# Transformer block with sparse attention, latent attention, gated merge and FFN

A Trainium2 kernel in Tile, and a series of changes to it. Each change is traced through the code, then its result is given.

The kernel computes one block for 512 tokens of width 1024: modulated norm, input projections, windowed, selected and compressed sparse attention, latent attention, a gated merge, and an FFN. Most float32 matmuls are split into float32r high and low parts whose products TensorE adds up in PSUM, whose pools are `mm` (4 slots), `sc` and `tp` (2 each). Weight chunks pass through the four-slot tags `raw`, `whi` and `wlo` of `wp`, and finished `gates` and `y_nsa` tiles leave through `spill` to DRAM. The fillers are generators (`gates`, `y_nsa`, `mods`, `latent_stats`) that `side` steps by quota while an attention phase or projection is traced. Tile orders data dependences and hands out slots, and `note` adds edges that put a paced filler matmul behind an earlier main PE instruction.

## The inputs

The reference program's inputs, by name, type and shape:

~~~text
x: float32 [1, 512, 1024]
c: float32 [1, 1024]
positions: int32 [1, 512]
ada_w: float32 [1, 1024, 6144]
ada_b: float32 [1, 6144]
norm1_gain: float32 [1, 1024]
w_in: float32 [1, 1024, 4408]
mla_q_a_gain: float32 [1, 768]
mla_w_q_b: float32 [1, 768, 768]
mla_kv_a_gain: float32 [1, 256]
mla_w_kv_b: float32 [1, 256, 1024]
mla_q_gain: float32 [1, 96]
mla_k_gain: float32 [1, 96]
nsa_q_gain: float32 [1, 64]
nsa_kc_gain: float32 [1, 64]
nsa_ks_gain: float32 [1, 64]
nsa_kw_gain: float32 [1, 64]
cmp_pos_k: float32 [1, 32, 64]
cmp_w1_k: float32 [1, 2048, 256]
cmp_w2_k: float32 [1, 256, 64]
cmp_pos_v: float32 [1, 32, 64]
cmp_w1_v: float32 [1, 2048, 256]
cmp_w2_v: float32 [1, 256, 64]
w_o_mla: float32 [1, 512, 1024]
w_o_nsa: float32 [1, 512, 1024]
w_out: float32 [1, 1024, 1024]
norm2_gain: float32 [1, 1024]
ffn_w_gate: float32 [1, 1024, 2816]
ffn_w_up: float32 [1, 1024, 2816]
ffn_w_down: float32 [1, 2816, 1024]
~~~

## The kernel

This version passes the check below. Parts that the changes do not touch are left out, as marked.

~~~python
from contextlib import ExitStack
import numpy as np
import concourse.bass as bass
import concourse.tile as tile
from concourse import mybir
from concourse._compat import with_exitstack
from concourse.masks import make_identity
F32 = mybir.dt.float32
F32R = mybir.dt.float32r
I32 = mybir.dt.int32
BF16 = mybir.dt.bfloat16
AF = mybir.ActivationFunctionType
ALU = mybir.AluOpType
AX = mybir.AxisListType
PSUM = bass.MemoryType.PSUM
DRAM = bass.MemoryType.DRAM
P = 128
S = 512
NT = S // P
D = 1024
KD = D // P
EPS = 1e-6
DIRECT = 3
FETCH_AT = 2
PACE_D = 16
PACE_F = 24
FILL_LEAD = 1
FILL_CUT = 2
YM_AHEAD = 1
PACE_Y = 8
FETCH_AHEAD = 4
EF_POOL = 1
MOD_LAG = 2
D_GATES = 88
E0_GATES = 8
E_GATES = 0
F_FILL = 64
E_MODS = 4
F_MODS = 4
GS_BUFS = 1
Y_MODS = 4
W_MODS = 4
BIG = 1e30
QL = 768
KVL = 256
NH = 8
MQK = 96
SEG_A = 0
SEG_B = 1056
SEG_C = 2360
# ... lines 51 to 55 left out
INV_FREQ = INV_FREQ_32 + INV_FREQ_32[::2]
NF = len(INV_FREQ)
C_WIN = 0
C_CMP = C_WIN + 384
C_FREQ = C_CMP + 128
C_VALID = C_FREQ + NF
C_MASK = C_VALID + 1
C_END = C_MASK + 512
def shape_constants():
    c = np.zeros((P, C_END), np.float32)
    p = np.arange(P)[:, None]
    k = np.arange(P)[None, :]
    c[:, C_MASK + 384 : C_END] = np.where(k <= p, 0.0, BIG)
    c[:, C_WIN : C_WIN + 128] = np.where(k <= p, 0.0, BIG)
    c[:, C_WIN + 256 : C_WIN + 384] = np.where(k > p, 0.0, BIG)
    n = np.arange(32)[None, :]
    for t in range(NT):
        ok = (16 * n + 31 <= 128 * t + p) & (n < 31)
        c[:, C_CMP + 32 * t : C_CMP + 32 * t + 32] = np.where(ok, 0.0, BIG)
    c[:, C_FREQ : C_FREQ + NF] = np.array(INV_FREQ, np.float32)[None, :]
    c[:, C_VALID] = (np.arange(P) >= 31).astype(np.float32)
    return c
def two_pi_parts():
    from fractions import Fraction
    pi = Fraction(3141592653589793238462643383279502884197, 10**39)
    def parts(value, bits, count):
        out = []
        for _ in range(count - 1):
# ... lines 84 to 91 left out
            q = Fraction(v.numerator // v.denominator) * Fraction(2) ** e
            out.append(float(q))
            value -= q
        out.append(float(np.float32(float(value))))
        return out
    big = 2 * pi * 1024
    return float(1 / big), parts(big, 12, 3), float(1 / (2 * pi)), parts(2 * pi, 12, 3)
@with_exitstack
def hybrid_block(ctx, tc, a, out):
    nc = tc.nc
    sp = nc.sync
    class Paced:
        fill = False
        def __init__(self, engine):
            self.engine, self.log, self.pace, self.gate, self.last = engine, [], 0, None, None
        def follow(self, ins, earlier):
            info = mybir.DependencyInfo(mybir.DependencyClass.NoSync, mybir.DependencyReason.DATA)
            tc.add_manual_dep(ins, earlier.name, info, reason="paced")
        def note(self, ins):
            if self.gate is not None:
                self.follow(ins, self.gate)
            if not Paced.fill:
                self.log.append(ins)
            elif len(self.log) >= self.pace > 0:
                self.follow(ins, self.log[-self.pace])
# ... lines 117 to 127 left out
    def f32v(ap):
        return ap.bitcast(F32)
    def hi_of(dst, src, scale=1.0):
        act.activation(out=dst, in_=src, func=AF.Copy, scale=scale)
    def lo_of(dst, src, hi, eng=None):
        (eng or dve).tensor_tensor(out=dst, in0=src, in1=f32v(hi), op=ALU.subtract)
    def scope():
        return ctx.enter_context(ExitStack())
    cst = ctx.enter_context(tc.tile_pool(name="cst", bufs=1))
    wp = ctx.enter_context(tc.tile_pool(name="wp", bufs=4))
    mm = ctx.enter_context(tc.tile_pool(name="mm", bufs=4, space=PSUM))
    sc = ctx.enter_context(tc.tile_pool(name="sc", bufs=2, space=PSUM))
    tp = ctx.enter_context(tc.tile_pool(name="tp", bufs=2, space=PSUM))
    dr = ctx.enter_context(tc.tile_pool(name="dr", bufs=1, space=DRAM))
    ident = cst.tile([P, P], F32, name="ident")
    make_identity(nc, ident)
    ones = cst.tile([P, P], F32, name="ones")
    pool.memset(ones, 1.0)
    warm = cst.tile([P, 1], F32, name="warm")
# ... lines 147 to 149 left out
    hpool = hp.enter_context(tc.tile_pool(name="hpool", bufs=1))
    sp0 = s0.enter_context(tc.tile_pool(name="sp0", bufs=1, reuse_waits="tile"))
    c8 = sp0.tile([8, P], F32, name="c8")
    act.dma_start(out=c8, in_=a["c"].rearrange("o (k p) -> (o k) p", p=P))
    vec = sp0.tile([56, P], F32, name="vec")
    vec2 = cst.tile([50, P], F32, name="vec2")
# ... lines 156 to 161 left out
    for t in range(NT):
        xt = sp0.tile([P, D], F32, name=f"x{t}")
        sp.dma_start(out=xt, in_=a["x"][0, t * P : (t + 1) * P, :])
        x_sb.append(xt)
    pt = tp.tile([P, S], F32, name="pt", tag="tp")
    pe.transpose(pt[:, :8], c8, ident[:8, :8])
    csil = cst.tile([P, 8], F32, name="csil")
    act.activation(out=csil, in_=pt[:, :8], func=AF.Silu)
    cols = cst.tile([P, 56], F32, name="cols")
    pt = tp.tile([P, S], F32, name="pt", tag="tp")
    pe.transpose(pt[:, :56], vec, ident[:56, :56])
    dve.tensor_copy(out=cols, in_=pt[:, :56])
    def rsqrt(dst, src, pool_, tag):
        n = src.shape[-1]
        rows = src.shape[0]
        yi = pool_.tile([P, n], I32, name=f"rq_i_{tag}", tag=f"rq_i{n}", bufs=2)[:rows]
        hx = pool_.tile([P, n], F32, name=f"rq_h_{tag}", tag=f"rq_h{n}", bufs=2)[:rows]
        m = pool_.tile([P, n], F32, name=f"rq_m_{tag}", tag=f"rq_m{n}", bufs=2)[:rows]
# ... lines 180 to 187 left out
    ss = cst.tile([P, NT + 1], F32, name="ss")
    rstd = cst.tile([P, NT], F32, name="rstd")
    def square(e, t, cs, o):
        junk = sp0.tile([P, D], BF16, name=f"junk{t}", tag=f"junk{e}", bufs=1)[:, cs]
# ... lines 192 to 211 left out
    def wchunk(src, parts, n, eng_lo=None, cut=1):
        raw = wp.tile([P, 1024], F32, name="raw", tag="raw")
        rv = raw[:, : parts * n].rearrange("p (a n) -> p a n", a=parts)
        sp.dma_start(out=rv, in_=src)
        h = wp.tile([P, 1024], F32R, name="whi", tag="whi")
        l = wp.tile([P, 1024], F32R, name="wlo", tag="wlo")
# ... lines 218 to 224 left out
    def rows(w, r0, parts, c0, n):
        return w[r0 : r0 + parts * P, c0 : c0 + n].rearrange("(a p) n -> p a n", p=P)
    fill_at = [0, 1]
    def fill_lo():
        fill_at[0] += 1
        return dve if fill_at[0] % fill_at[1] else pool, FILL_CUT
    turn_at = [0]
    def turn_psum(nm):
        turn_at[0] += 1
        if turn_at[0] % 2:
            return tp.tile([P, 4, P], F32, name=nm, tag="tp")
        return sc.tile([P, 4, P], F32, name=nm, tag="sc")
    def run(gen):
        for _ in gen:
            pass
    def steps(gen, n):
        for _ in range(n):
            if next(gen, "end") == "end":
                break
    def later(gen, n):
        Paced.fill = True
        steps(gen, n)
        Paced.fill = False
    def as_filler(gen):
        while True:
            Paced.fill = True
            end = next(gen, "end") == "end"
            Paced.fill = False
            if end:
                return
            yield
    def weave(main, side, n=1, every=1):
        for i, _ in enumerate(main):
            if i % every == every - 1:
                steps(side, n)
    def mix(*pairs):
        todo = [[g, n, 0] for g, n in pairs if n]
        while todo:
# ... lines 263 to 269 left out
        def __init__(self):
            self.jobs = []
        def start(self, total, *quotas):
            self.total, self.at = total, 0
            self.jobs = [[g, q, 0] for g, q in quotas]
# ... lines 275 to 281 left out
    def with_side(gen):
        for _ in gen:
            side.tick()
    def gemm_tok(A, w, kt, c0, n, consume, tag="", eng_lo=None):
        ps = [mm.tile([P, S], F32, name=f"g{tag}{t}", tag="mm") for t in range(NT)]
# ... lines 287 to 300 left out
    def gemm_wide(A, w, kt, c0, na, nb, consume_a, consume_b, hook=None, pair_first=False, eng_lo=None):
        pa = [mm.tile([P, S], F32, name=f"wa{t}", tag="mm") for t in range(NT)]
        pb = [sc.tile([P, 2, 256], F32, name=f"wb{j}", tag="sc") for j in range(2)]
# ... lines 304 to 330 left out
    hT = [(hpool.tile([P, S], F32R, name=f"hTh{k}"), hpool.tile([P, S], F32R, name=f"hTl{k}")) for k in range(KD)]
    modc = cst.tile([P, 6, KD], F32, name="modc")
    def mod_column(k):
        pm = tp.tile([P, S], F32, name="pm", tag="tp")
        terms, accs = [], []
        soft = -1 if k == 0 else 1
        for r0 in range(0, KD, 4):
            raw = sp0.tile([P, 1024], F32, name="araw", tag="araw", bufs=6)
# ... lines 339 to 341 left out
            for r in range(r0, r0 + 4):
# ... lines 343 to 347 left out
                acc = sp0.tile([P, 2 * P], F32, name=f"acc{k}_{r}", tag="acc", bufs=4) if r <= soft or not accs else accs[-1]
# ... lines 349 to 370 left out
    def scale_column(slot, gain):
        o = modc[:, slot, :]
        dve.scalar_tensor_tensor(out=o, in0=o, scalar=1.0, in1=gain, op0=ALU.add, op1=ALU.mult)
    def make_h(k):
        pt = tp.tile([P, S], F32, name=f"px{k}", tag="tp")
# ... lines 376 to 387 left out
        h = sp0.tile([P, S], F32, name=f"h{k}", tag="h", bufs=2)
# ... lines 389 to 400 left out
    def hA(k, t):
        return hT[k][0][:, t * P : (t + 1) * P], hT[k][1][:, t * P : (t + 1) * P]
    w_in = a["w_in"][0]
    tab_st = scope()
    tab = tab_st.enter_context(tc.tile_pool(name="tab", bufs=1, side="right", reuse_waits="tile"))
    zb_st = scope()
    zbp = zb_st.enter_context(tc.tile_pool(name="zbp", bufs=1, side="right", reuse_waits="tile"))
    UQ = [zbp.tile([P, 8, 64], F32, name=f"UQ{t}") for t in range(NT)]
    UK = [zbp.tile([P, 4, 64], F32, name=f"UK{t}") for t in range(NT)]
    ZC = [zbp.tile([P, 2, P], F32, name=f"ZC{t}") for t in range(NT)]
    VS = [[tab.tile([P, 2, P], F32R, name=f"V{j}_{t}") for t in range(NT)] for j in range(2)]
    gn = tab.tile([P, NT, 24], F32, name="gn")
    def stack_v(dst, src):
        hi_of(dst[:, :, 0:64], src)
        lo_of(dst[:, :, 64:128], src, dst[:, :, 0:64])
    def use_q(t, ps):
        act.activation(out=UQ[t].rearrange("p h d -> p (h d)"), in_=ps, func=AF.Copy)
    def use_c(t, ps):
        dve.tensor_copy(out=ZC[t].rearrange("p a b -> p (a b)"), in_=ps)
    def use_s(t, ps):
        act.activation(out=UK[t][:, 0:2, :].rearrange("p h d -> p (h d)"), in_=ps[:, 0:128], func=AF.Copy)
        stack_v(VS[0][t], ps[:, 128:256].rearrange("p (g d) -> p g d", g=2))
# ... lines 423 to 426 left out
    def small_loads():
        kc_t = tab.tile([P, C_MASK], F32, name="consts")
        km_t = cst.tile([P, 512], F32, name="mask")
# ... lines 430 to 434 left out
        posi = cst.tile([P, 5], I32, name="posi")
# ... lines 436 to 446 left out
        g_q = cst.tile([P, 32], F32, name="g_q")
        g_k = cst.tile([P, 32], F32, name="g_k")
        g_n = cst.tile([P, 4, 64], F32, name="g_n")
# ... lines 450 to 457 left out
    cols2 = cst.tile([P, 50], F32, name="cols2")
    pt = tp.tile([P, S], F32, name="pt", tag="tp")
# ... lines 460 to 464 left out
    onp = onp_st.enter_context(tc.tile_pool(name="onp", bufs=1, reuse_waits="tile"))
    za_st = scope()
    zap = za_st.enter_context(tc.tile_pool(name="zap", bufs=1, reuse_waits="tile"))
    cp_st = scope()
    cpp = cp_st.enter_context(tc.tile_pool(name="cpp", bufs=1, side="right", reuse_waits="tile"))
    inv_big, big_parts, inv_2pi, pi_parts = two_pi_parts()
    MAGIC = 12582912.0
    NA = 5 * NF
    posf = cst.tile([P, 5], F32, name="posf")
    dve.tensor_copy(out=posf, in_=posi)
    trig = cpp.tile([P, 4, 5, NF], F32, name="trig", tag="FF", bufs=1)
# ... lines 476 to 492 left out
    sin_t = cst.tile([P, 5, NF], F32, name="sin_t")
    nsin_t = cst.tile([P, 5, NF], F32, name="nsin_t")
# ... lines 495 to 500 left out
    c2m = cst.tile([P, NT, 2, 16], F32, name="c2m")
    c2n = cst.tile([P, 5, 2, 8], F32, name="c2n")
# ... lines 503 to 505 left out
    def rope(eng, x, c2, s, ns, pool_, tag):
        rows_, h, r = x.shape
        hf = r // 2
        B = pool_.tile([P, h, r], F32, name=f"rp_{tag}", tag=f"rp{h}_{r}", bufs=2)[:rows_]
# ... lines 510 to 514 left out
    KW = 1088
    KH = tab.tile([P, 2, KW], F32R, name="KH")
    KL = tab.tile([P, 2, KW], F32R, name="KL")
    QS = tab.tile([P, NH, S], F32R, name="QS")
    VC = tab.tile([32, 2, P], F32R, name="VC")
    KSO, KWO, KCO = 576, 32, (0, 544)
    dve.tensor_scalar(out=g_n[:, 0, :], in0=g_n[:, 0, :], scalar1=-0.125, scalar2=None, op0=ALU.mult)
    def split_dup(src, offs, n):
        for o in offs:
            hi_of(KH[:, :, o : o + n], src)
            lo_of(KL[:, :, o : o + n], src, KH[:, :, o : o + n])
    zA = [zap.tile([P, 1056], F32, name=f"zA{t}") for t in range(NT)]
# ... lines 527 to 538 left out
    FULL = slice(0, P)
    def norm_rows(xs, h, nm):
        ms = cpp.tile([P, NT, h], F32, name=f"ms{nm}")
        rs = cpp.tile([P, NT, h], F32, name=f"rs{nm}")
        for t in range(NT):
            sq = cpp.tile([P, h, 64], F32, name=f"sq{nm}{t}", tag="FF", bufs=1)
# ... lines 545 to 551 left out
    def prep_q():
        for rs in norm_rows(UQ, 8, "q"):
            yield
        for t in range(NT):
# ... lines 556 to 560 left out
            pq = tp.tile([P, 4, P], F32, name=f"pq{t}", tag="tp")
# ... lines 562 to 570 left out
    def prep_k():
        for rs in norm_rows(UK, 4, "k"):
            yield
        for t in range(NT):
# ... lines 575 to 579 left out
            kd = cpp.tile([P, 4, 2, 64], F32, name=f"kd{t}", tag="kd", bufs=1)
# ... lines 581 to 583 left out
            pk = tp.tile([P, 4, P], F32, name=f"pk{t}", tag="tp")
# ... lines 585 to 598 left out
    def compress_blocks(i, nm):
        X2 = cpp.tile([P, 2, 528], F32, name=f"X2_{i}", tag="X2", bufs=1)
        pool.memset(X2[:, :, 511:528], 0.0)
        pt = tp.tile([P, S], F32, name="pt", tag="tp")
# ... lines 603 to 609 left out
        FS = cpp.tile([P, 16, P], F32R, name=f"FS{i}", tag="FS", bufs=1)
        posc = cols2[:, (V_PK, V_PV)[i] : (V_PK, V_PV)[i] + 16]
        for half in range(2):
            hs = slice(8 * half, 8 * half + 8)
            FF = cpp.tile([P, 8, 64], F32, name=f"FF{i}{half}", tag="FF", bufs=1)
# ... lines 615 to 622 left out
    def compress_w1(i, nm):
        FS = cmp_state[i]
        ph = sc.tile([P, S], F32, name="ph", tag="sc") if i else mm.tile([P, S], F32, name="ph", tag="mm")
# ... lines 626 to 633 left out
    def compress_w2(i, nm):
        ph = cmp_state[i]
        hd = cpp.tile([64, 256], F32, name=f"hid{i}", tag="hid", bufs=1)
# ... lines 637 to 640 left out
        pt = tp.tile([P, S], F32, name="pt", tag="tp")
        for j in range(2):
            pe.transpose(pt[:, j * 64 : (j + 1) * 64], hd[:, j * P : (j + 1) * P], ident[:64, :64])
        hidT = cpp.tile([P, 2, 64], F32, name=f"hidT{i}", tag="hidT", bufs=1)
        dve.tensor_copy(out=hidT.rearrange("p a b -> p (a b)"), in_=pt[:, :128])
        w2 = cpp.tile([P, 2, 64], F32, name=f"w2{i}", tag="w2", bufs=1)
        pool.dma_start(out=w2, in_=a[f"cmp_w2_{nm}"][0].rearrange("(j p) d -> p j d", p=P))
        po = tp.tile([P, S], F32, name="po", tag="tp")
# ... lines 649 to 652 left out
    def compress_out(i, nm):
        po = cmp_state[i]
        if i == 0:
            kcr = cpp.tile([64, 1, 64], F32, name="kcr")
            sk = cpp.tile([64, 2], F32, name="sk")
            kcd = cpp.tile([64, 2, 64], F32, name="kcd")
# ... lines 659 to 667 left out
            pt = tp.tile([P, S], F32, name="pt", tag="tp")
            pe.transpose(pt[:, :64], kcd.rearrange("p a b -> p (a b)"), ident[:64, :64])
            split_dup(pt[:, :64].rearrange("p (g n) -> p g n", g=2), KCO, 32)
        else:
            for g in range(2):
                src = po[32 * g : 32 * g + 32, :64]
                hi_of(VC[:, g, 0:64], src)
                vt = cpp.tile([32, 64], F32, name=f"vt{g}", tag="vt", bufs=2)
# ... lines 676 to 683 left out
    def chain(*gens):
        for g in gens:
            yield from g
    st = cst.tile([P, NT, 2], F32, name="st")
    vq = cst.tile([P, NT], F32, name="vq")
    rkv = cst.tile([P, NT], F32, name="rkv")
    skp = cst.tile([P, NT], F32, name="skp")
    kpr = cst.tile([P, NT, 32], F32, name="kpr")
    dve.tensor_scalar(out=g_q, in0=g_q, scalar1=float(np.float32(-(MQK ** -0.5))), scalar2=None, op0=ALU.mult)
    vkv = cst.tile([P, NT], F32, name="vkv")
    rkv2 = cst.tile([P, NT], F32, name="rkv2")
    def tables_m(t):
        return c2m[:, t, :, :].rearrange("p a b -> p (a b)"), sin_t[:, t, 0:16], nsin_t[:, t, 0:16]
    def latent_stats(pool_):
        for t in range(NT):
            jk = pool_.tile([P, QL], BF16, name="jk", tag="s2", bufs=8)
            act.activation(out=jk, in_=zA[t][:, 0:QL], func=AF.Square, accum_out=st[:, t, 0:1])
            act.activation(out=jk[:, :KVL], in_=zA[t][:, QL : QL + KVL], func=AF.Square, accum_out=st[:, t, 1:2])
            act.activation(out=jk[:, :32], in_=zA[t][:, QL + KVL : 1056], func=AF.Square, accum_out=skp[:, t : t + 1])
            dve.tensor_tensor(out=kpr[:, t, :], in0=zA[t][:, QL + KVL : 1056], in1=g_k, op=ALU.mult)
            rope(pool, kpr[:, t : t + 1, :], *tables_m(t), pool_, f"kp{t}")
            yield
        dve.tensor_scalar(out=vq, in0=st[:, :, 0], scalar1=EPS / QL, scalar2=EPS * EPS, op0=ALU.mult, op1=ALU.add)
        dve.tensor_scalar(out=vkv, in0=st[:, :, 1], scalar1=1.0 / KVL, scalar2=EPS, op0=ALU.mult, op1=ALU.add)
        rsqrt(rkv, vkv, cst, "kv")
        dve.tensor_tensor(out=rkv2, in0=rkv, in1=rkv, op=ALU.mult)
        dve.tensor_scalar(out=rkv2, in0=rkv2, scalar1=1.0 / MQK, scalar2=None, op0=ALU.mult)
        dve.tensor_scalar(out=skp, in0=skp, scalar1=1.0 / MQK, scalar2=EPS, op0=ALU.mult, op1=ALU.add)
        yield
    segb2 = gemm_wide(hA, w_in, KD, SEG_B + 768, 280, 256, use_w, use_s, pair_first=True)
    pq, pk = prep_q(), prep_k()
    K, V = (0, "k"), (1, "v")
# ... lines 716 to 723 left out
    spilled = [dr.tile([4, P, S], F32, name=f"spill{i}") for i in range(6)]
    def turned_mm(ps, cols, A, h, l, first, last):
        for i, o in enumerate(ps):
            c = slice(cols + i * P, cols + (i + 1) * P)
            pe.matmul(o, h[:, c], A[0], start=first, stop=False)
            pe.matmul(o, h[:, c], A[1], start=False, stop=False)
            pe.matmul(o, l[:, c], A[0], start=False, stop=last)
    spill_src = {}
    def spill(ps, at):
        if "pool" in spill_src:
            gs = spill_src["pool"].tile([P, S], F32, name="gs", tag="gs", bufs=spill_src["bufs"])
        else:
            gs = wp.tile([P, 1024], F32, name="gs", tag="raw")[:, :S]
        act.activation(out=gs, in_=ps, func=AF.Copy)
        sp.dma_start(out=spilled[at // 4][at % 4], in_=gs)
    def ahead(jobs, lead=1, eng=lambda: ()):
        ready = [wchunk(*job, *eng()) for job in jobs[:lead]]
        for i in range(len(jobs)):
            if i + lead < len(jobs):
                ready.append(wchunk(*jobs[i + lead], *eng()))
            yield ready.pop(0)
    def gates():
        jobs = [(rows(w_in, 0, KD, SEG_C + c, P), KD, P) for c in range(0, 2 * D, P)]
        for i, (h, l) in enumerate(ahead(jobs, FILL_LEAD, fill_lo)):
            ps = mm.tile([P, S], F32, name="gp", tag="mm")
            for k in range(KD):
# ... lines 750 to 752 left out
                yield
    def y_nsa():
        jobs = [(rows(a["w_o_nsa"][0], 0, 4, c, 256), 4, 256) for c in range(0, D, 256)]
        for i, (h, l) in enumerate(ahead(jobs, FILL_LEAD, fill_lo)):
            for j in range(2):
                ps = mm.tile([P, S], F32, name="yn", tag="mm")
                for k in range(4):
                    turned_mm([ps], j * P, (on_h[k], on_l[k]), h[:, k, :], l[:, k, :], k == 0, k == 3)
                    if k == 3:
                        spill(ps, 16 + 2 * i + j)
                    yield
    strip_src = {}
    def strip():
        if "pool" in strip_src:
            return strip_src["pool"].tile([P, 1024], F32, name="strip", tag="strip", bufs=1)
        return wp.tile([P, 1024], F32, name="raw", tag="raw")
    mods_done = set()
    def mods():
# ... lines 771 to 775 left out
        def finish(acc, m, slot, hf):
            pm = tp.tile([P, S], F32, name="pm", tag="tp")
# ... lines 778 to 783 left out
        def finish_row(acc, m, slot, hf):
            if hf == 0:
                gt[slot] = mcp.tile([P, D], F32, name=f"gt{slot}", tag="gt", bufs=1)
            o = gt[slot][:, hf * S : (hf + 1) * S]
            sp.dma_start(out=o, in_=a["ada_b"][:, m * D + hf * S : m * D + (hf + 1) * S].broadcast_to([P, S]))
            pm = tp.tile([P, S], F32, name="pm", tag="tp")
            pe.matmul(pm, ones, acc, start=True, stop=True)
            dve.tensor_tensor(out=o, in0=pm, in1=o, op=ALU.add)
        for m, slot in ((2, 4), (3, 2), (4, 3), (5, 5)):
            done = finish if slot < 4 else finish_row
            for hf in range(2):
                acc = mcp.tile([P, S], F32, name="macc", tag="macc", bufs=2)
                for r0 in range(0, KD, 2):
# ... lines 797 to 807 left out
                    yield
                late.append((done, acc, m, slot, hf))
        yield
        yield
# ... lines 812 to 814 left out
    def need_mod(slot):
        while (slot, 1) not in mods_done:
            steps(mods_gen, 1)
    gates_gen = gates()
    yn_gen = y_nsa()
    mods_gen = mods()
    on_h = [onp.tile([P, S], F32R, name=f"onh{j}") for j in range(4)]
    on_l = [onp.tile([P, S], F32R, name=f"onl{j}") for j in range(4)]
    def nsa_scores(nat, t, g, state):
        nw = min(t + 1, 3)
        sm = nat.tile([P, 4, 3], F32, name="sm", tag="sm")
        cm = nat.tile([P, 4, 32], F32, name="cm", tag="cm")
        sel, win = [], []
        nk = P * (t + 1)
        wo, co = KWO + P * (3 - t), KCO[0] if t == 3 else KCO[1]
        lo_c = min(wo, co)
        wn = P * nw + 32
        state[:] = [sel, win, cm]
        for r in range(4):
            h = 4 * g + r
            q = QS[:, h, t * P : (t + 1) * P]
            pw = sc.tile([P, S], F32, name="pw", tag="sc")
            pe.matmul(pw[:, :wn], q, KH[:, g, lo_c : lo_c + wn], start=True, stop=False)
            pe.matmul(pw[:, :wn], q, KL[:, g, lo_c : lo_c + wn], start=False, stop=True)
            s2 = nat.tile([P, 384], F32, name="s2", tag="s2", bufs=8)
            mn = nat.tile([P, 2], F32, name="mn", tag="mn", bufs=4)
            wv = pw[:, wo - lo_c : wo - lo_c + P * nw]
            dve.tensor_tensor(out=cm[:, r, :], in0=pw[:, co - lo_c : co - lo_c + 32],
                              in1=kc_t[:, C_CMP + 32 * t : C_CMP + 32 * t + 32], op=ALU.add)
            dve.tensor_tensor_reduce(out=s2[:, : P * nw], in0=wv, in1=kc_t[:, C_WIN : C_WIN + P * nw],
                                     scale=1.0, scalar=3e38, op0=ALU.add, op1=ALU.min, accum_out=mn[:, 1:2])
            act.activation(out=s2[:, : P * nw], in_=s2[:, : P * nw], func=AF.Exp, scale=-1.0, bias=mn[:, 1:2], accum_out=sm[:, r, 2:3])
            win.append(s2)
            ps = sc.tile([P, S], F32, name="ps", tag="sc")
            pe.matmul(ps[:, :nk], q, KH[:, g, KSO : KSO + nk], start=True, stop=False)
            pe.matmul(ps[:, :nk], q, KL[:, g, KSO : KSO + nk], start=False, stop=True)
            s1 = nat.tile([P, S], F32, name="s1", tag="s1", bufs=8)
            dve.tensor_tensor_reduce(out=s1[:, :nk], in0=ps[:, :nk], in1=km_t[:, 512 - nk : 512],
                                     scale=1.0, scalar=3e38, op0=ALU.add, op1=ALU.min, accum_out=mn[:, 0:1])
            act.activation(out=s1[:, :nk], in_=s1[:, :nk], func=AF.Exp, scale=-1.0, bias=mn[:, 0:1], accum_out=sm[:, r, 1:2])
            sel.append(s1)
            yield
        mc = nat.tile([P, 4], F32, name="mc", tag="mc")
        dve.tensor_reduce(out=mc, in_=cm, axis=AX.X, op=ALU.min)
        dve.tensor_tensor(out=cm, in0=cm, in1=mc.unsqueeze(2).broadcast_to([P, 4, 32]), op=ALU.subtract)
        act.activation(out=cm, in_=cm, func=AF.Exp, scale=-1.0)
        dve.tensor_reduce(out=sm[:, :, 0], in_=cm, axis=AX.X, op=ALU.add)
        dve.reciprocal(out=sm, in_=sm)
        dve.tensor_tensor(out=sm, in0=sm, in1=gn[:, t, 12 * g : 12 * g + 12].rearrange("p (r b) -> p r b", b=3), op=ALU.mult)
        dve.tensor_tensor(out=cm, in0=cm, in1=sm[:, :, 0:1].broadcast_to([P, 4, 32]), op=ALU.mult)
        for r in range(4):
            pool.tensor_scalar(out=sel[r][:, :nk], in0=sel[r][:, :nk], scalar1=sm[:, r, 1:2], scalar2=1.0, op0=ALU.mult, op1=ALU.mult)
            dve.tensor_scalar(out=win[r][:, : P * nw], in0=win[r][:, : P * nw], scalar1=sm[:, r, 2:3], scalar2=None, op0=ALU.mult)
        yield
    def nsa_values(nat, t, g, state):
        nw = min(t + 1, 3)
        sel, win, cm = state
        av = mm.tile([P, S], F32, name="av", tag="mm")
        blocks = [(32, cm, None, VC[:, g, :])]
        blocks += [(P, win, i, VS[1][t - i][:, g, :]) for i in range(nw)]
        blocks += [(P, sel, j, VS[0][j][:, g, :]) for j in range(t + 1)]
        for bi, (kk, src, j, v) in enumerate(blocks):
            pt = tp.tile([P, 4, P], F32, name="pt", tag="tp")
            for r in range(4):
                s_ap = src[:, r, :] if j is None else src[r][:, j * P : (j + 1) * P]
                pe.transpose(pt[:kk, r, :], s_ap, ident)
            pt = pt[:kk].rearrange("p a b -> p (a b)")
            phi = nat.tile([P, S], F32R, name="phi", tag="phi", bufs=2)[:kk]
            plo = nat.tile([P, S], F32R, name="plo", tag="plo", bufs=2)[:kk]
            hi_of(phi, pt)
            lo_of(plo, pt, phi)
            pe.matmul(av, v, phi, start=(bi == 0), stop=False)
            pe.matmul(av, v, plo, start=False, stop=(bi == len(blocks) - 1))
            yield
        avv = av.rearrange("p (a two b) -> p a two b", a=2, two=2)
        of = nat.tile([P, 2, P], F32, name="of", tag="of", bufs=1)
        tcol = slice(t * P, (t + 1) * P)
        for par in range(2):
            top = slice(64 * par, 64 * par + 64)
            bot = slice(64 * (1 - par), 64 * (1 - par) + 64)
            act.activation(out=of[top, :, :], in_=avv[bot, :, par, :], func=AF.Copy)
            dve.tensor_tensor(out=of[top, :, :], in0=of[top, :, :], in1=avv[top, :, par, :], op=ALU.add)
        for j in range(2):
            hi_of(on_h[2 * g + j][:, tcol], of[:, j, :])
            lo_of(on_l[2 * g + j][:, tcol], of[:, j, :], on_h[2 * g + j][:, tcol], pool)
        yield
    with tc.tile_pool(name="nat", bufs=2, side="right", reuse_waits="tile") as nat:
        pe.pace = PACE_D
        spill_src.update(pool=nat, bufs=2)
        units = [(t, g) for t in range(NT) for g in range(2)]
        states = [[] for _ in units]
        nb = lambda u: 1 + units[u][0] + 1 + min(units[u][0] + 1, 3) + 1
        stats = latent_stats(nat)
        side.start(5 * len(units) + sum(nb(u) for u in range(len(units))), (gates_gen, D_GATES), (stats, 8))
        with_side(nsa_scores(nat, *units[0], states[0]))
        for u in range(len(units)):
            pairs = [(nsa_values(nat, *units[u], states[u]), nb(u))]
            if u + 1 < len(units):
                pairs.append((nsa_scores(nat, *units[u + 1], states[u + 1]), 5))
            with_side(mix(*pairs))
    nsa_last = pe.log[-1]
    spill_src.clear()
# ... lines 917 to 920 left out
    mcp = mc_st.enter_context(tc.tile_pool(name="mcp", bufs=1, side="right", reuse_waits="tile"))
    mt_st = scope()
    mt = mt_st.enter_context(tc.tile_pool(name="mt", bufs=1, side="right", reuse_waits="tile"))
    qn = [mt.tile([P, NH, MQK], F32, name=f"qn{t}") for t in range(NT)]
    kn = [mt.tile([P, NH, MQK], F32, name=f"kn{t}") for t in range(NT)]
    VM = [mt.tile([P, NH, P], F32R, name=f"VM{t}") for t in range(NT)]
    with tc.tile_pool(name="mp", bufs=1, side="right", reuse_waits="tile") as mp:
        cT = [None] * 8
        def latent_cols(*ks):
            for k in ks:
# ... lines 931 to 935 left out
                ch = mp.tile([P, S], F32R, name=f"cTh{k}")
                cl = mp.tile([P, S], F32R, name=f"cTl{k}")
# ... lines 938 to 942 left out
        pe.gate = nsa_last
        later(gates_gen, E0_GATES)
        pe.gate = None
        q_cols = latent_cols(*range(6))
        def sel_ct(off):
            return lambda k, t: (cT[off + k][0][:, t * P : (t + 1) * P], cT[off + k][1][:, t * P : (t + 1) * P])
        msq = mt.tile([P, 2, NT, 4], F32, name="msq")
        msk = mp.tile([P, 2, NT, 4], F32, name="msk")
        rsq = mt.tile([P, 2, NT, 4], F32, name="rsq")
        rsk = mp.tile([P, 2, NT, 4], F32, name="rsk")
        def each_t(v, n):
            return v.unsqueeze(2).broadcast_to([P, NT, n])
        def flat(v):
            return v.rearrange("p t h -> p (t h)")
        def use_q(c):
            hs = slice(4 * c, 4 * c + 4)
            def f(t, ps):
                pv = ps.rearrange("p (h d) -> p h d", h=4)
                jq = mp.tile([P, 4, MQK], F32, name="jq", tag="jq", bufs=2)
# ... lines 962 to 966 left out
            return f
        def norm_q(c):
            hs = slice(4 * c, 4 * c + 4)
            dve.scalar_tensor_tensor(out=msq[:, c], in0=msq[:, c], scalar=1.0 / MQK, in1=each_t(vq, 4), op0=ALU.mult, op1=ALU.add)
            rsqrt(flat(rsq[:, c]), flat(msq[:, c]), mt, f"q{c}")
            yield
            for u in range(NT):
                dve.tensor_tensor(out=qn[u][:, hs, :], in0=qn[u][:, hs, :],
                                  in1=rsq[:, c, u, :].unsqueeze(2).broadcast_to([P, 4, MQK]), op=ALU.mult)
                yield
        def use_kv(c):
            hs = slice(4 * c, 4 * c + 4)
            def f(t, ps):
                pv = ps.rearrange("p (h d) -> p h d", h=4)
                jq = mp.tile([P, 4, MQK], F32, name="jq", tag="jq", bufs=2)
# ... lines 982 to 999 left out
            return f
        side.start(2 * 7 + 2 * 8, (gates_gen, E_GATES), (mods_gen, E_MODS))
        for c in range(2):
            with_side(mix((gemm_tok(sel_ct(6), a["mla_w_kv_b"][0], 2, 512 * c, 512, use_kv(c), tag=f"k{c}"), 5), (part(q_cols, 3), 3)))
        za_st.close()
        qk_st = scope()
        qkp = qk_st.enter_context(tc.tile_pool(name="qkp", bufs=2, reuse_waits="tile"))
        for c in range(2):
            with_side(gemm_tok(sel_ct(0), a["mla_w_q_b"][0], 6, 384 * c, 384, use_q(c), tag=f"q{c}"))
            if c == 0:
                run(norm_q(0))
    omp_st = scope()
    omp = omp_st.enter_context(tc.tile_pool(name="omp", bufs=1, reuse_waits="tile"))
    om_h = [omp.tile([P, S], F32R, name=f"omh{j}") for j in range(4)]
    om_l = [omp.tile([P, S], F32R, name=f"oml{j}") for j in range(4)]
    def mla_heads(mat, h, qk):
        for nm, src, gc in (("q", qn, V_GQ), ("k", kn, V_GK)):
            gcol = cols2[:MQK, gc : gc + 1]
            pt = mm.tile([P, S], F32, name="pt", tag="mm")
            for t in range(NT):
                pe.transpose(pt[:MQK, t * P : (t + 1) * P], src[t][:, h, :], ident)
            th = qkp.tile([P, S], F32R, name=f"{nm}h", tag=f"{nm}h")[:MQK]
            tl = qkp.tile([P, S], F32R, name=f"{nm}l", tag=f"{nm}l")[:MQK]
# ... lines 1023 to 1026 left out
    def mla_scores(mat, h, qk, sl):
        qh, ql, kh, kl = qk
        sm = mat.tile([P, NT], F32, name="sm", tag="sm")
        mn = mat.tile([P, NT], F32, name="mn", tag="mn")
        for t in range(NT):
            nk = P * (t + 1)
            tcol = slice(t * P, (t + 1) * P)
            ps = sc.tile([P, S], F32, name="ps", tag="sc")
            pe.matmul(ps[:, :nk], qh[:, tcol], kh[:, :nk], start=True, stop=False)
            pe.matmul(ps[:, :nk], qh[:, tcol], kl[:, :nk], start=False, stop=False)
            pe.matmul(ps[:, :nk], ql[:, tcol], kh[:, :nk], start=False, stop=True)
            s1 = mat.tile([P, nk], F32, name="s1", tag=f"s{t}")
            dve.tensor_tensor_reduce(out=s1, in0=ps[:, :nk], in1=km_t[:, 512 - nk : 512],
                                     scale=1.0, scalar=3e38, op0=ALU.add, op1=ALU.min, accum_out=mn[:, t : t + 1])
            act.activation(out=s1, in_=s1, func=AF.Exp, scale=-1.0, bias=mn[:, t : t + 1], accum_out=sm[:, t : t + 1])
            sl.append(s1)
            yield
        dve.reciprocal(out=sm, in_=sm)
        for t in range(NT):
            e = pool if t == 3 else dve
            e.tensor_scalar(out=sl[t], in0=sl[t], scalar1=sm[:, t : t + 1], scalar2=1.0, op0=ALU.mult, op1=ALU.mult)
        yield
    ofs = {}
    def mla_values(mat, h, sl):
        av = mm.tile([P, S], F32, name="av", tag="mm")
        for j in range(NT):
            pt = tp.tile([P, S], F32, name="pt", tag="tp")
            for t in range(j, NT):
                pe.transpose(pt[:, t * P : (t + 1) * P], sl[t][:, j * P : (j + 1) * P], ident)
            w = slice(j * P, S)
            phi = mat.tile([P, S], F32R, name="phi", tag="phi")
            plo = mat.tile([P, S], F32R, name="plo", tag="plo")
            hi_of(phi[:, w], pt[:, w])
            lo_of(plo[:, w], pt[:, w], phi[:, w])
            pe.matmul(av[:, w], VM[j][:, h, :], phi[:, w], start=(j == 0), stop=False)
            pe.matmul(av[:, w], VM[j][:, h, :], plo[:, w], start=False, stop=(j == NT - 1))
            yield
        par = h % 2
        top = slice(64 * par, 64 * par + 64)
        bot = slice(64 * (1 - par), 64 * (1 - par) + 64)
        if par == 0:
            ofs[0] = mat.tile([P, S], F32, name="of", tag="of", bufs=1)
        of = ofs[0]
        act.activation(out=of[top, :], in_=av[bot, :], func=AF.Copy)
        dve.tensor_tensor(out=of[top, :], in0=of[top, :], in1=av[top, :], op=ALU.add)
        if par == 1:
            hi_of(om_h[h // 2], of)
            lo_of(om_l[h // 2], of, om_h[h // 2], pool)
        yield
    ym_chunks = []
    def y_mla(c):
        if not ym_chunks:
            ym_chunks.extend([None] * 4)
        for i in range(c, min(c + 1 + YM_AHEAD, 4)):
            if ym_chunks[i] is None:
                ym_chunks[i] = wchunk(rows(a["w_o_mla"][0], 0, 4, 256 * i, 256), 4, 256)
        h, l = ym_chunks[c]
        ps = [mm.tile([P, S], F32, name=f"gym{c}", tag="mm") for _ in range(2)]
# ... lines 1085 to 1099 left out
    with tc.tile_pool(name="mat", bufs=2, side="right", reuse_waits="tile") as mat:
# ... lines 1101 to 1103 left out
        sl = [[] for _ in range(NH)]
        side.start(12 * NH, (chain(gates_gen, yn_gen), F_FILL), (mods_gen, F_MODS))
        with_side(mla_heads(mat, 0, qk[0]))
        with_side(mix((mla_scores(mat, 0, qk[0], sl[0]), 5), (mla_heads(mat, 1, qk[1]), 2)))
        for h in range(NH):
            pairs = [(mla_values(mat, h, sl[h]), 5)]
            if h == 0:
                pairs.append((as_filler(norm_q(1)), 5))
            if h + 1 < NH:
                pairs.append((mla_scores(mat, h + 1, qk[h + 1], sl[h + 1]), 5))
            if h + 2 < NH:
                pairs.append((mla_heads(mat, h + 2, qk[h + 2]), 2))
            if h == NH - 1:
                y_gen = y_mla(0)
                pe.pace = PACE_Y
                pairs.append((as_filler(part(y_gen, 3)), 3))
            with_side(mix(*pairs))
        mla_last = pe.log[-1]
        pe.pace = 0
        run(gates_gen)
        run(yn_gen)
    pe.gate = mla_last
    mt_st.close()
    mg_st = scope()
    mgp = mg_st.enter_context(tc.tile_pool(name="mgp", bufs=1, side="right", reuse_waits="tile"))
    mTh = mgp.tile([P, KD, S], F32R, name="mTh")
    mTl = mgp.tile([P, KD, S], F32R, name="mTl")
    gx_st = scope()
    gxp = gx_st.enter_context(tc.tile_pool(name="gxp", bufs=1, side="right", reuse_waits="tile"))
    gl = {}
    def fetch(k):
        c, j = k // 4, k % 4
        load = []
        for b, tag in enumerate(("gm", "gs", "yn")):
            gx = gxp.tile([P, S], F32, name=tag, tag=tag, bufs=4)
            sp.dma_start(out=gx, in_=spilled[2 * b + c][j])
            if b < 2:
                act.activation(out=gx, in_=gx, func=AF.Sigmoid)
            load.append(gx)
        pool.tensor_tensor(out=load[2], in0=load[2], in1=load[1], op=ALU.mult)
        gl[k] = load[0], load[2]
    for k in range(FETCH_AHEAD):
        fetch(k)
    ys = chain(y_gen, *[y_mla(c) for c in range(1, 4)])
    run(mix((ys, 24), (as_filler(part(mods_gen, 2 * Y_MODS)), 2 * Y_MODS)))
    gx_st.close()
    omp_st.close()
# ... lines 1151 to 1153 left out
    x2p = ctx.enter_context(tc.tile_pool(name="x2p", bufs=1, reuse_waits="tile"))
    x2 = [x2p.tile([P, D], F32, name=f"x2_{t}") for t in range(NT)]
    h2T = [(x2p.tile([P, S], F32R, name=f"h2h{k}"), x2p.tile([P, S], F32R, name=f"h2l{k}")) for k in range(KD)]
    midp = ctx.enter_context(tc.tile_pool(name="midp", bufs=4, reuse_waits="tile"))
    h2f = [midp.tile([P, 2, S], F32, name=f"h2f{j}", tag="mh") for j in range(4)]
# ... lines 1159 to 1161 left out
    hp2 = hp2_st.enter_context(tc.tile_pool(name="hp2", bufs=1, side="right", reuse_waits="tile"))
    s2 = hp2.tile([P, 2, NT], F32, name="ss2")
    r2 = hp2.tile([P, NT], F32, name="r2")
    def use_o(c):
        cs = slice(c * S, (c + 1) * S)
        def f(t, ps):
            tm = hp2.tile([P, S], F32, name="tm", tag="tm", bufs=2)
            dve.tensor_tensor(out=tm, in0=ps, in1=gt[4][:, cs], op=ALU.mult)
            dve.tensor_tensor(out=x2[t][:, cs], in0=x2[t][:, cs], in1=tm, op=ALU.add)
            junk = hp2.tile([P, S], BF16, name="junk", tag="junk", bufs=2)
            act.activation(out=junk, in_=x2[t][:, cs], func=AF.Square, accum_out=s2[:, c, t : t + 1])
        return f
    def mA(k, t):
        return mTh[:, k, t * P : (t + 1) * P], mTl[:, k, t * P : (t + 1) * P]
    def out_pairs():
        wt = {}
        use = use_o(1)
        for q in range(2):
            ps = {t: mm.tile([P, S], F32, name=f"wo{t}", tag="mm") for t in (2 * q, 2 * q + 1)}
# ... lines 1181 to 1195 left out
    def make_h2(q):
# ... lines 1197 to 1203 left out
        xs = [hp2.tile([P, D], F32, name="xs", tag="xs", bufs=4) for _ in range(2)]
# ... lines 1205 to 1210 left out
        for k0 in range(0, KD, 2):
            pt = tp.tile([P, 2, 2, P], F32, name="pt", tag="tp")
# ... lines 1213 to 1232 left out
    GU = (("g", wg), ("u", wu))
    def gu_psum():
        return {(nm, i): mm.tile([P, S], F32, name=f"f{nm}{i}", tag="mm") for nm in "gu" for i in range(2)}
# ... lines 1236 to 1245 left out
    def finish_mid(f0, sg, up=None):
        mh = midp.tile([P, 2, S], F32R, name="mh", tag="mh")
        ml = fp.tile([P, 2, S], F32R, name="ml", tag="ml", bufs=4)
# ... lines 1249 to 1255 left out
    def gu_finish(f0, ps):
        sg = fp.tile([P, 2, S], F32, name="sg", tag="sg", bufs=2)
# ... lines 1258 to 1261 left out
    LO, HI = slice(0, 256), slice(256, 512)
    FA, FB = slice(0, P), slice(P, 2 * P)
# ... lines 1264 to 1267 left out
    def h2_sums():
        def both(nm):
            return [h2s.tile([P, 4, 256], F32R, name=f"{nm}{e}") for e in "hl"]
# ... lines 1271 to 1285 left out
    def weight_sums(w, f0):
        raw = []
        for hf in range(2):
            r = wp.tile([P, 1024], F32, name="raw", tag="raw").rearrange("p (a n) -> p a n", a=4)
            sp.dma_start(out=r, in_=rows(w, hf * S, 4, f0 * P, 256))
            raw.append(r)
        def slot(v=None):
            h, l = (wp.tile([P, 1024], F32R, name=nm, tag=nm).rearrange("p (a n) -> p a n", a=4) for nm in ("whi", "wlo"))
            return h, l
        pick = lambda sl, c: [v[:, :, c] for v in sl]
        a11, a21, a12, a22 = raw[0][:, :, FA], raw[0][:, :, FB], raw[1][:, :, FA], raw[1][:, :, FB]
        s3 = fp.tile([P, 4, P], F32, name="s3", tag="s3", bufs=1)
        s24 = fp.tile([P, 4, 256], F32, name="s24", tag="s24", bufs=1)
# ... lines 1299 to 1313 left out
    def seven_products(w, f0):
        W = weight_sums(w, f0)
        X, Y = (mm.tile([P, 2, 256], F32, name=nm, tag="mm") for nm in ("fx", "fy"))
        A, B, C, D_ = X[:, 0], X[:, 1], Y[:, 0], Y[:, 1]
        def block(hf, toks):
            return lambda kk: [v[:, toks] for v in h2T[4 * hf + kk]]
        def total(nm):
            return lambda kk: [v[:, kk] for v in sums[nm]]
# ... lines 1322 to 1328 left out
        def keep(nm, o):
            v = fp.tile([P, 256], F32, name=nm, tag=nm, bufs=2)
# ... lines 1331 to 1345 left out
        g = fp.tile([P, 2, S], F32, name="gu", tag="sg", bufs=2)
# ... lines 1347 to 1349 left out
        d = fp.tile([P, 256], F32, name="md", tag="m5", bufs=2)
# ... lines 1351 to 1354 left out
    def plain(nm, w, f0):
        ps = {(nm, i): mm.tile([P, S], F32, name=f"f{nm}{i}", tag="mm") for i in range(2)}
# ... lines 1357 to 1360 left out
    def gate_up(f0):
        if f0 == 2:
            g = fp.tile([P, 2, S], F32, name="gu", tag="sg", bufs=2)
# ... lines 1364 to 1394 left out
    h2s = ctx.enter_context(tc.tile_pool(name="h2s", bufs=1, reuse_waits="tile"))
    fp = ctx.enter_context(tc.tile_pool(name="fp", bufs=1, side="right", reuse_waits="tile"))
    strip_src["pool"] = fp
    for k0 in range(0, KD, 4):
        early.append(wchunk(rows(wg, k0 * P, 4, 2 * P, 256), 4, 256))
    sg_first = gu_finish(0, ps_first)
    sums_gen = h2_sums()
    next(sums_gen)
    early.append(wchunk(rows(wu, 0, 4, 2 * P, 256), 4, 256))
    run(sums_gen)
    finish_mid(0, sg_first)
    def store(c, t, ps):
        cs = slice(c * S, (c + 1) * S)
        tm = fp.tile([P, S], F32, name="tm", tag="tm", bufs=2)
# ... lines 1409 to 1411 left out
    def down(f0, f1, last):
        for c in range(2):
            ps = [mm.tile([P, S], F32, name=f"d{t}", tag="mm") for t in range(NT)]
            tail = last and c == 1
            wt = []
            for f in range(f0, f1, 2):
                wt.append((f, wchunk(rows(wd, f * P, 2, c * S, S), 2, S)))
                if not tail:
                    down_matmuls(ps, range(NT), wt.pop(), f0, f1)
# ... lines 1421 to 1437 left out
    for i, (f0, f1) in enumerate(parts):
# ... lines 1439 to 1441 left out
        if i == 0:
            run(mods_gen)
            need_mod(5)
        down(f0, f1, i == len(parts) - 1)
_INS = ["x", "c", "positions", "ada_w", "ada_b", "norm1_gain", "w_in", "mla_q_a_gain", "mla_w_q_b",
        "mla_kv_a_gain", "mla_w_kv_b", "mla_q_gain", "mla_k_gain", "nsa_q_gain", "nsa_kc_gain",
        "nsa_ks_gain", "nsa_kw_gain", "cmp_pos_k", "cmp_w1_k", "cmp_w2_k", "cmp_pos_v", "cmp_w1_v",
        "cmp_w2_v", "w_o_mla", "w_o_nsa", "w_out", "norm2_gain", "ffn_w_gate", "ffn_w_up", "ffn_w_down"]
_OUTS = [((1, 512, 1024), "float32")]
def kernel(**inputs):
    import concourse.bacc as bacc
    from concourse.bass_utils import run_bass_kernel_spmd
    nc = bacc.Bacc("TRN2", target_bir_lowering=False, num_devices=1)
    arrays, aps = {}, {}
    for name in _INS + ["consts"]:
        v = shape_constants() if name == "consts" else np.ascontiguousarray(np.asarray(inputs[name]))
        arrays[f"in_{name}_dram"] = v
        aps[name] = nc.dram_tensor(f"in_{name}_dram", v.shape, mybir.dt.from_np(v.dtype), kind="ExternalInput").ap()
    shape, dtype = _OUTS[0]
    out = nc.dram_tensor("out_0_dram", shape, mybir.dt.from_np(np.dtype(dtype)), kind="ExternalOutput").ap()
    with tile.TileContext(nc, schedule_with_timeline_sim=True) as tc:
        hybrid_block(tc, aps, out)
    r = run_bass_kernel_spmd(nc, [arrays], core_ids=[0])
    return r.results[0]["out_0_dram"]
~~~

## The check

Each version is built for the chip and then run in the instruction-level simulator with its race detector on. The run must end, and the outputs must be finite and agree with the reference within bounds. A version can fail by a data race (a PSUM bank conflict among them), a semaphore race, a deadlock, NaN or inf, wrong values, a read of memory that it has not written, or a refusal by the build. The simulator fills memory that was never written with NaN and refuses most reads of bytes that still belong to an earlier tile. Tile gives a tile its slot at its first write; tiles of one tag take their slots in the order in which the code first writes them, while other ready work may be reordered; a deadlock over slots is found when the kernel is built.

## Change 1, to the kernel above

~~~diff
--- before.py
+++ after.py
@@ -905,7 +905,7 @@
         states = [[] for _ in units]
         nb = lambda u: 1 + units[u][0] + 1 + min(units[u][0] + 1, 3) + 1
         stats = latent_stats(nat)
-        side.start(5 * len(units) + sum(nb(u) for u in range(len(units))), (gates_gen, D_GATES), (stats, 8))
+        side.start(5 * len(units) + sum(nb(u) for u in range(len(units))), (gates_gen, D_GATES), (stats, 60))
         with_side(nsa_scores(nat, *units[0], states[0]))
         for u in range(len(units)):
             pairs = [(nsa_values(nat, *units[u], states[u]), nb(u))]
~~~

The side quota of `latent_stats` in the `nat` phase rises from 8 to 60, so its steps are issued within the first few ticks. Two things are to be checked: whether the `jk` tiles of tag `s2` get slots among the `s2` tiles of `nsa_scores` without a circular wait, and whether `zA`, `g_k` and the rope tables are written before `latent_stats` reads them.

`s2` has `bufs=8`, and a `jk` of 768 BF16 is as large as an `s2` of 384 F32: 1536 bytes per partition. `side.start` counts 40 + 54 = 94 ticks, so a quota of 60 puts the four `jk` steps in the first seven. Five of those ticks belong to `nsa_scores` of unit 0, which opens four `s2`; the next two open at most two more for unit 1.

A `jk` therefore meets at most six open `s2` and is the seventh of eight. Its three ACT squares stand side by side and read only `zA`, so its slot comes back without waiting for a score or a value. No circle forms.

`latent_stats` reads `zA`, `g_k`, `c2m`, `sin_t` and `nsin_t`. A generator's body runs only when stepped, so either quota traces it inside the `nat` block. Around it run `nsa_scores`, `nsa_values` and `gates`, which write none of these. The move passes no writer, Tile holds each read behind its write, and `za_st.close()` comes only in the `mp` block.

Verdict: it passes the check.

Result: the version passed the check.

## Change 2, to the kernel above

~~~diff
--- before.py
+++ after.py
@@ -31,10 +31,10 @@
 FETCH_AHEAD = 4
 EF_POOL = 1
 MOD_LAG = 2
-D_GATES = 88
-E0_GATES = 8
-E_GATES = 0
-F_FILL = 64
+D_GATES = 84
+E0_GATES = 6
+E_GATES = 4
+F_FILL = 66
 E_MODS = 4
 F_MODS = 4
 GS_BUFS = 1
~~~

The filler quotas move from 88, 8, 0 and 64 to 84, 6, 4 and 66, shifting where `gates` pauses between phases. Two things are to be checked: whether an `mm` tile that `gates` holds across a pause can be finished without waiting on `gemm_tok` matmuls that need its slot, and whether every `gp` tile is spilled through a `gs` buffer that is free at that point.

`gates` takes eight steps per `gp`. 84 + 6 = 90 steps leave the twelfth `gp` open after k = 1, and `E_GATES` 4 brings it to k = 5. Its k = 6 and 7 come in the `F_FILL` phase, after both q calls of `gemm_tok`. `mm` has four slots: `gp` keeps one, `gq00` to `gq02` take three, and `gq03` waits.

Six k of 384 columns need three chunks of the 1024-wide `whi`. Of its four slots `gates` holds two, the current chunk and, by `FILL_LEAD`, the next. The first two q chunks hold the others until `gq03` has read them. The third chunk gets no slot, so `gq00` to `gq02` cannot finish. Only k = 6 and 7 would free the `gp` and its chunk, but `note` makes them follow `self.log[-self.pace]`. With `PACE_F` 24 that is a matmul of the second q call, whose tiles take `mm` slots after `gq03`. The circle is closed.

Each `gs` has one copy and one store, so eleven spills go through; the twelfth `gp` is never complete.

Verdict: it deadlocks.

Result: the version deadlocked.

~~~text
DeadlockException: Deadlock detected!
Tile gt5_6486 (needed by I-6487, InstDMACopy from kernel.py::788) is waiting for a slot of tag 'gt' of pool 'mcp' (bufs=1); all of that tag's slots are held by gt4_4663.
Tile whi_3897 (needed by I-3899, InstActivation from kernel.py::123) is waiting for a slot of tag 'whi' (without tag= or offset=, a tile's tag is its name) of pool 'wp' (bufs=4); all of that tag's slots are held by whi_3467, whi_3575, whi_3837, whi_3867.
Tile gq03_3834 (needed by I-3850, InstMatmult from kernel.py::123) is waiting for a slot of tag 'mm' of pool 'mm' (bufs=4); all of that tag's slots are held by gp_3581, gq00_3831, gq01_3832, gq02_3833.
[cut]
~~~

## Change 3, to the kernel above

~~~diff
--- before.py
+++ after.py
@@ -1037,7 +1037,7 @@
             pe.matmul(ps[:, :nk], ql[:, tcol], kh[:, :nk], start=False, stop=True)
             s1 = mat.tile([P, nk], F32, name="s1", tag=f"s{t}")
             dve.tensor_tensor_reduce(out=s1, in0=ps[:, :nk], in1=km_t[:, 512 - nk : 512],
-                                     scale=1.0, scalar=3e38, op0=ALU.add, op1=ALU.min, accum_out=mn[:, t : t + 1])
+                                     scale=rsq[:, h // 4, t, h % 4 : h % 4 + 1], scalar=3e38, op0=ALU.add, op1=ALU.min, accum_out=mn[:, t : t + 1])
             act.activation(out=s1, in_=s1, func=AF.Exp, scale=-1.0, bias=mn[:, t : t + 1], accum_out=sm[:, t : t + 1])
             sl.append(s1)
             yield
@@ -1108,7 +1108,7 @@
         for h in range(NH):
             pairs = [(mla_values(mat, h, sl[h]), 5)]
             if h == 0:
-                pairs.append((as_filler(norm_q(1)), 5))
+                pairs.append((as_filler(norm_q(1)), 1))
             if h + 1 < NH:
                 pairs.append((mla_scores(mat, h + 1, qk[h + 1], sl[h + 1]), 5))
             if h + 2 < NH:
@@ -1451,7 +1451,7 @@
 def kernel(**inputs):
     import concourse.bacc as bacc
     from concourse.bass_utils import run_bass_kernel_spmd
-    nc = bacc.Bacc("TRN2", target_bir_lowering=False, num_devices=1)
+    nc = bacc.Bacc("TRN2", target_bir_lowering=False, num_devices=1, dynamic_dma_scratch_size=2048)
     arrays, aps = {}, {}
     for name in _INS + ["consts"]:
         v = shape_constants() if name == "consts" else np.ascontiguousarray(np.asarray(inputs[name]))
~~~

The scores' `tensor_tensor_reduce` takes `rsq` as its scale, the number beside `norm_q(1)` in its `mix` pair becomes 1 instead of 5, and `dynamic_dma_scratch_size` becomes 2048. Two things are to be checked: whether each of the eight heads has its queries multiplied by `rsq` exactly once, counting `norm_q(0)`, and whether `tensor_tensor_reduce` accepts a per-partition scale and leaves `s1` and `mn` correctly scaled and masked.

`run(norm_q(0))` still runs to its end after the first q call. Past its first `yield` it multiplies `qn[u][:, hs, :]`, heads 0 to 3, by `rsq[:, c, u, :]` for all four `u`. The body of `mix` is left out: if it takes one step of `norm_q(1)`, that computes `rsq[:, 1]` and stops before the multiplications, so heads 4 to 7 reach `mla_heads` raw; if it runs the generator to its end, they are multiplied as well.

The new `scale=rsq[:, h // 4, t, h % 4 : h % 4 + 1]` applies to every `h`. Heads 4 to 7 then carry the factor once or twice, but heads 0 to 3 carry it twice either way. `rsq` is the reciprocal root of a row's mean square over 96 plus `vq`, so it is 1 only by chance. The extra factor multiplies the exponent of the softmax, and dividing by `sm` does not cancel it.

The operand is [P, 1], and partition p of `ps` is query `t * P + p`, the row that `rsq` describes. The Trainium skill's page "VectorE: DVE Perf Modes" allows a per-partition scalar. Mask columns hold 0.0 or `BIG`, and a positive row factor keeps both roles and the place of the minimum. Masking survives; the attention weights of heads 0 to 3 are wrong.

Verdict: it gives wrong values.

Result: the version gave wrong values.

~~~text
output 0 (1, 512, 1024): relative error 8.390e-01 (under 2e-2 is asked for); farthest at (0, 180, 543): -124.85015869140625 for -5.729891300201416
~~~

## Change 4, to the kernel above

~~~diff
--- before.py
+++ after.py
@@ -750,7 +750,8 @@
                 turned_mm([ps], 0, hT[k], h[:, k, :], l[:, k, :], k == 0, k == KD - 1)
                 if k == KD - 1:
                     spill(ps, i)
-                yield
+                if k % 2:
+                    yield
     def y_nsa():
         jobs = [(rows(a["w_o_nsa"][0], 0, 4, c, 256), 4, 256) for c in range(0, D, 256)]
         for i, (h, l) in enumerate(ahead(jobs, FILL_LEAD, fill_lo)):
@@ -760,7 +761,8 @@
                     turned_mm([ps], j * P, (on_h[k], on_l[k]), h[:, k, :], l[:, k, :], k == 0, k == 3)
                     if k == 3:
                         spill(ps, 16 + 2 * i + j)
-                    yield
+                    if k % 2:
+                        yield
     strip_src = {}
     def strip():
         if "pool" in strip_src:
~~~

`gates` and `y_nsa` now yield after every second `k`, so each filler step issues twice the matmuls while the quotas stay as they were. Two things are to be checked: whether the `gp` and `yn` tiles still take and release `mm` slots without a circular wait against the main work, and whether each `spill` finds a free `gs` slot at the faster rate.

`gates` has 16 jobs of eight k. With `if k % 2` it pauses four times per job, 64 in all, and k = 7 both spills and pauses. `D_GATES` 88 exceeds 64, so all sixteen `gp` close inside the `nat` block; the quota of `latent_stats`, 8 for five steps, already outlasts its generator this way. There `mm` holds one `gp` and one `av` of four, and `whi` holds the current and the next chunk.

`E0_GATES` then finds an ended generator, and each `gemm_tok` has all four `mm` slots. `y_nsa` makes 16 steps; 64 in 96 ticks end them within 24. Beside its one `yn` stand an `av` and a `pt` of `mla_heads`. The two tiles of `y_mla` come only with the last head. In trace order these phases never have more than four `mm` tiles open at once, and `note` ties a filler only to main work traced before it, so no circle arises.

In `spill` each `gs` has one ACT copy and one store, with `bufs=2` in `nat`. A third spill waits for the first store, whose data need nothing but its own copy. The faster rate lengthens that wait without turning it back on itself.

Verdict: it passes the check.

Result: the version passed the check.

## Change 5, on top of change 1

~~~diff
--- before.py
+++ after.py
@@ -31,10 +31,10 @@
 FETCH_AHEAD = 4
 EF_POOL = 1
 MOD_LAG = 2
-D_GATES = 88
-E0_GATES = 8
-E_GATES = 0
-F_FILL = 64
+D_GATES = 36
+E0_GATES = 4
+E_GATES = 4
+F_FILL = 60
 E_MODS = 4
 F_MODS = 4
 GS_BUFS = 1
@@ -760,7 +760,8 @@
                     turned_mm([ps], j * P, (on_h[k], on_l[k]), h[:, k, :], l[:, k, :], k == 0, k == 3)
                     if k == 3:
                         spill(ps, 16 + 2 * i + j)
-                    yield
+                    if k % 2:
+                        yield
     strip_src = {}
     def strip():
         if "pool" in strip_src:
~~~

The filler quotas become 36, 4, 4 and 60, and `y_nsa` yields after every second `k` while `gates` still yields after each. Two things are to be checked: whether a `gp` tile in `mm` left open among the `gemm_tok` calls can close without waiting on matmuls that need its slot, and whether the closing `run` calls can finish the remaining fillers while `y_mla` holds `mm` tiles.

`gates` still takes eight steps per `gp`: 36 + 4 = 40 closes five tiles. `E_GATES` 4 over 30 ticks makes its first step within eight ticks, inside the 16 of the kv calls (5 and 3 for each `c`). So the sixth `gp` opens before the first q call and reaches only k = 3; k = 4 to 7 come in the `F_FILL` phase.

With `gp` holding one of four `mm` slots, `gq00` to `gq02` take the rest and `gq03` waits. Six k of 384 columns need three 1024-wide `whi` chunks. `gates` holds two of the four slots (the current chunk and the `FILL_LEAD` one), and two q chunks hold the others until `gq03` reads them. The third chunk has no slot, so no `gq0` tile finishes. The `gp` waits for k = 4, which `note` puts behind `self.log[-self.pace]`. `PACE_F` 24 back, past at most eight transposes, stands a matmul of the second q call, whose tiles come after `gq03` in `mm`. Each waits for the other.

The closing `run` calls need one `gp` beside two `y_mla` tiles, three of four, but they stand behind this circle.

Verdict: it deadlocks.

Result: the version deadlocked.

~~~text
DeadlockException: Deadlock detected!
Tile gt5_6486 (needed by I-6487, InstDMACopy from kernel.py::789) is waiting for a slot of tag 'gt' of pool 'mcp' (bufs=1); all of that tag's slots are held by gt4_4440.
Tile whi_3675 (needed by I-3677, InstActivation from kernel.py::123) is waiting for a slot of tag 'whi' (without tag= or offset=, a tile's tag is its name) of pool 'wp' (bufs=4); all of that tag's slots are held by whi_3207, whi_3473, whi_3615, whi_3645.
Tile gq03_3612 (needed by I-3628, InstMatmult from kernel.py::123) is waiting for a slot of tag 'mm' of pool 'mm' (bufs=4); all of that tag's slots are held by gp_3479, gq00_3609, gq01_3610, gq02_3611.
[cut]
~~~

## Change 6, on top of change 4

This one passes the check and is taken as given; later changes start from it.

~~~diff
--- before.py
+++ after.py
@@ -31,10 +31,10 @@
 FETCH_AHEAD = 4
 EF_POOL = 1
 MOD_LAG = 2
-D_GATES = 88
-E0_GATES = 8
-E_GATES = 0
-F_FILL = 64
+D_GATES = 36
+E0_GATES = 4
+E_GATES = 4
+F_FILL = 60
 E_MODS = 4
 F_MODS = 4
 GS_BUFS = 1
@@ -907,7 +907,7 @@
         states = [[] for _ in units]
         nb = lambda u: 1 + units[u][0] + 1 + min(units[u][0] + 1, 3) + 1
         stats = latent_stats(nat)
-        side.start(5 * len(units) + sum(nb(u) for u in range(len(units))), (gates_gen, D_GATES), (stats, 8))
+        side.start(5 * len(units) + sum(nb(u) for u in range(len(units))), (gates_gen, D_GATES), (stats, 60))
         with_side(nsa_scores(nat, *units[0], states[0]))
         for u in range(len(units)):
             pairs = [(nsa_values(nat, *units[u], states[u]), nb(u))]
~~~

## Change 7, on top of change 6

~~~diff
--- before.py
+++ after.py
@@ -750,8 +750,7 @@
                 turned_mm([ps], 0, hT[k], h[:, k, :], l[:, k, :], k == 0, k == KD - 1)
                 if k == KD - 1:
                     spill(ps, i)
-                if k % 2:
-                    yield
+                yield
     def y_nsa():
         jobs = [(rows(a["w_o_nsa"][0], 0, 4, c, 256), 4, 256) for c in range(0, D, 256)]
         for i, (h, l) in enumerate(ahead(jobs, FILL_LEAD, fill_lo)):
@@ -761,8 +760,7 @@
                     turned_mm([ps], j * P, (on_h[k], on_l[k]), h[:, k, :], l[:, k, :], k == 0, k == 3)
                     if k == 3:
                         spill(ps, 16 + 2 * i + j)
-                    if k % 2:
-                        yield
+                    yield
     strip_src = {}
     def strip():
         if "pool" in strip_src:
@@ -907,7 +905,7 @@
         states = [[] for _ in units]
         nb = lambda u: 1 + units[u][0] + 1 + min(units[u][0] + 1, 3) + 1
         stats = latent_stats(nat)
-        side.start(5 * len(units) + sum(nb(u) for u in range(len(units))), (gates_gen, D_GATES), (stats, 60))
+        side.start(5 * len(units) + sum(nb(u) for u in range(len(units))), (gates_gen, D_GATES), (stats, 8))
         with_side(nsa_scores(nat, *units[0], states[0]))
         for u in range(len(units)):
             pairs = [(nsa_values(nat, *units[u], states[u]), nb(u))]
~~~

`gates` and `y_nsa` yield after every `k` again and `latent_stats` returns to a quota of 8, while the filler quotas stay 36, 4, 4 and 60. Two things are to be checked: whether a `gp` tile left open across the `gemm_tok` calls can close without waiting on matmuls that need its `mm` slot, and whether the closing `run` calls can finish the rest beside `y_mla`'s open tiles.

Forty steps, 36 and 4, close five `gp` tiles of eight k each. The four steps of `E_GATES` are spread over 30 ticks, the first within eight, while the kv calls fill 16 (5 and 3 for each `c`). They open the sixth `gp` ahead of the first q call and carry it to k = 3. Its k = 4 to 7 are stepped under `F_FILL`.

The first q call needs four `mm` tiles; `gp` leaves three slots, so `gq03` waits for one. `gq00` to `gq02` end only with the third weight chunk, as a 1024-wide `whi` holds two k of 384 columns. `gates` keeps two `whi` slots, its current chunk and the one fetched ahead. The first two q chunks keep the other two until `gq03` reads them. Closing `gp` would break this, but `note` orders its k = 4 behind the main PE instruction 24 back (`PACE_F`). That is a matmul of the second q call, whose tiles follow `gq03` in the tag. Nothing in the circle can move.

For the `run` calls, at least 44 + 60 = 104 steps close thirteen tiles, and one `gp` beside the two tiles of `y_mla` fits four slots. The circle lies earlier.

Verdict: it deadlocks.

Result: the version deadlocked.

~~~text
DeadlockException: Deadlock detected!
Tile gt5_6486 (needed by I-6487, InstDMACopy from kernel.py::788) is waiting for a slot of tag 'gt' of pool 'mcp' (bufs=1); all of that tag's slots are held by gt4_4440.
Tile whi_3675 (needed by I-3677, InstActivation from kernel.py::123) is waiting for a slot of tag 'whi' (without tag= or offset=, a tile's tag is its name) of pool 'wp' (bufs=4); all of that tag's slots are held by whi_3207, whi_3473, whi_3615, whi_3645.
Tile gq03_3612 (needed by I-3628, InstMatmult from kernel.py::123) is waiting for a slot of tag 'mm' of pool 'mm' (bufs=4); all of that tag's slots are held by gp_3479, gq00_3609, gq01_3610, gq02_3611.
[cut]
~~~
